# A change to a kernel

A Trainium2 kernel in Tile for eight cores. Each change is traced through the code before it is run; then its result is given, and at the end why.

## The inputs

From the reference program:

~~~python
D_MODEL = 1024
BATCH = 1
SEQ = 512
DEPTH = 1
SB_HEADS = 8
SB_HEAD_DIM = 64
SB_WIDTH = SB_HEADS * SB_HEAD_DIM
SB_BLOCK = 128
POOL_WINDOWS = (2, 4, 8, 16)
POOL_GROUPS = 4
POOL_GROUP_DIM = 64
POOL_WIDTH = POOL_GROUPS * POOL_GROUP_DIM
GM_GROUPS = 4
GM_GROUP_DIM = 64
GM_WIDTH = GM_GROUPS * GM_GROUP_DIM
GM_CHUNK = 128
N_BRANCH = 3
D_FF = 4 * D_MODEL
RMS_EPS = 1e-6
IN_SIZES = (SB_WIDTH, SB_WIDTH, SB_WIDTH, POOL_WIDTH, GM_WIDTH, GM_WIDTH, N_BRANCH * D_MODEL)
D_IN = sum(IN_SIZES)
IN_SPLITS = tuple(int(s) for s in np.cumsum(IN_SIZES)[:-1])
kernel_name = "hybrid_stickbreak_pool_gmlp_block"
_drawn_inputs = setup_float32
def setup_float32(seed: int = 0) -> dict:
    key = jax.random.key(0)
    ks = jax.random.split(key, 18)
    def nrm(k, shape, scale):
        return jax.random.normal(k, shape, jnp.float32) * scale
    def gain(k, shape):
        return 1.0 + 0.05 * jax.random.normal(k, shape, jnp.float32)
    return {
        "x": nrm(ks[0], (BATCH, SEQ, D_MODEL), 1.0),
        "w_in": nrm(ks[1], (DEPTH, D_MODEL, D_IN), D_MODEL ** -0.5),
        "w_pool": nrm(ks[2], (DEPTH, POOL_GROUPS, POOL_GROUP_DIM, POOL_GROUP_DIM), POOL_GROUP_DIM ** -0.5),
        "pool_scale": gain(ks[3], (DEPTH, POOL_WIDTH)),
        "gm_gain": gain(ks[4], (DEPTH, GM_WIDTH)),
        "w_spatial": nrm(ks[5], (DEPTH, GM_GROUPS, GM_CHUNK, GM_CHUNK), GM_CHUNK ** -0.5),
        "b_spatial": gain(ks[6], (DEPTH, GM_GROUPS, GM_CHUNK)),
        "w_br_sb": nrm(ks[7], (DEPTH, SB_WIDTH, D_MODEL), SB_WIDTH ** -0.5),
        "w_br_pool": nrm(ks[8], (DEPTH, POOL_WIDTH, D_MODEL), POOL_WIDTH ** -0.5),
        "w_br_gm": nrm(ks[9], (DEPTH, GM_WIDTH, D_MODEL), GM_WIDTH ** -0.5),
        "w_out": nrm(ks[10], (DEPTH, D_MODEL, D_MODEL), D_MODEL ** -0.5),
        "g_mix_pre": gain(ks[11], (DEPTH, D_MODEL)),
        "g_mix_post": gain(ks[12], (DEPTH, D_MODEL)),
        "g_ff_pre": gain(ks[13], (DEPTH, D_MODEL)),
        "g_ff_post": gain(ks[14], (DEPTH, D_MODEL)),
        "w_ff_in": nrm(ks[15], (DEPTH, D_MODEL, D_FF), D_MODEL ** -0.5),
        "w_ff_out": nrm(ks[16], (DEPTH, D_FF, D_MODEL), D_FF ** -0.5),
    }
def setup_float32(seed=0):
    import zlib
    import numpy as np
    out = dict(_drawn_inputs(seed))
    spreads = {}
    factors = {'gm_gain': 4.758, 'b_spatial': 3.078}
    for name, (base, spread) in spreads.items():
        noise = np.random.default_rng([zlib.crc32(name.encode()), seed]).standard_normal(out[name].shape)
        drawn = base * np.exp(spread * noise) if base else spread * noise
        out[name] = __import__('jax').numpy.asarray(drawn.astype(out[name].dtype))
    for name, factor in factors.items():
        out[name] = (out[name] * factor).astype(out[name].dtype)
    return out
def setup_inputs():
    return {k: jnp.asarray(v).astype(jnp.bfloat16) for k, v in setup_float32(0).items()}
~~~

## The kernel

This version passes the check below.

~~~python
import numpy as np
import ml_dtypes
from concourse import mybir, bass
from concourse import replica_groups as rg
BF = mybir.dt.bfloat16
F32 = mybir.dt.float32
AF = mybir.ActivationFunctionType
OP = mybir.AluOpType
ET = mybir.EngineType
GROUPS = [list(range(8))]
EPS = 1e-6
S8 = ("core_a", "core_b", "hbm")
LNSET = "natural_log_exp_and_others"
GESET = "gelu_apprx_tanh_and_others"
def input_shard_spec():
    return {
        "x": (None, S8, None),
        "w_spatial": (None, None, "hbm", None),
        "b_spatial": (None, None, "hbm"),
        "w_br_sb": (None, None, S8),
        "w_br_pool": (None, None, S8),
        "w_br_gm": (None, None, S8),
        "w_out": (None, S8, None),
        "w_ff_in": (None, None, S8),
        "w_ff_out": (None, S8, None),
    }
def pool_bands():
    b = np.zeros((2, 80, 4, 64), np.float32)
    for v in range(2):
        for g in range(4):
            w = 2 ** (g + 1)
            for t in range(64):
                n = min(t + 1, w) if v == 0 else w
                b[v, t + 17 - w:t + 17, g, t] = 1.0 / n
                b[v, t + 16, g, t] -= 1.0
    return b.astype(ml_dtypes.bfloat16)
def kernel(tc, ins, outs):
    nc = tc.nc
    with tc.sbuf_pool(name="sb", bufs=1) as sb, tc.psum_pool(name="ps", bufs=1) as pp:
        with tc.manual_schedule(engines={ET.PE, ET.Activation, ET.DVE, ET.SP}):
            body(tc, nc, ins, outs[0], sb, pp)
def body(tc, nc, ins, out, sb, pp):
    V, A, G, T, SP = nc.vector, nc.scalar, nc.gpsimd, nc.tensor, nc.sync
    def bank(i, shape, dt=F32):
        return pp.tile(shape, dt, tag=f"b{i}", name=f"b{i}")
    def st(shape, dt, name):
        return sb.tile(shape, dt, name=name)
    def mm(out, lhsT, rhs, start, stop):
        return T.matmul(out, lhsT, rhs, start=start, stop=stop, skip_group_check=True)
    def after(load, dep):
        tc.add_manual_dep(load.ins, dep.ins.name, mybir.DependencyInfo(mybir.DependencyClass.Sync, mybir.DependencyReason.DATA), reason="order")
    def gather(dst, src, pat, stream, **kw):
        with tc.collective(replica_groups=GROUPS, shared_outs=[dst], sems=1, stream=stream) as cc:
            inc = cc.remote_dma_broadcast_einops(dst, src, remote_sem=cc.sems[0], **pat, **kw)
            cc.wait_inc(cc.sems[0], inc, acquire=[dst])
        return cc.last_trigger
    gr1 = st([8, 128], BF, "gr1")
    A.dma_start(out=gr1[:], in_=ins["g_mix_pre"][0].rearrange("(k p) -> k p", p=128))
    A.preload_act_table_set(LNSET)
    xs = st([64, 1024], BF, "xs")
    SP.dma_start(out=xs[:], in_=ins["x"][0])
    wr = ins["w_in"][0].rearrange("(k p) n -> p k n", p=128)
    wqk = st([128, 8, 128], BF, "wqk")
    wv = st([128, 8, 64], BF, "wv")
    wuv = st([128, 8, 512], BF, "wuv")
    SP.dma_start(out=wuv[:, 0:4], in_=wr[:, 0:4, 1792:2304])
    SP.dma_start(out=wuv[:, 4:8], in_=wr[:, 4:8, 1792:2304])
    pid = nc.partition_id()
    SP.dma_start(out=wqk[:, :, 0:64], in_=wr[:, :, bass.ds(pid * 64, 64)])
    SP.dma_start(out=wqk[:, :, 64:128], in_=wr[:, :, bass.ds(pid * 64 + 512, 64)])
    gr = st([20, 128], BF, "gr")
    for i, nm in enumerate(("g_mix_post", "g_ff_pre")):
        SP.dma_start(out=gr[8 * i:8 * i + 8], in_=ins[nm][0].rearrange("(k p) -> k p", p=128))
    for i, nm in enumerate(("pool_scale", "gm_gain")):
        SP.dma_start(out=gr[16 + 2 * i:18 + 2 * i], in_=ins[nm][0].rearrange("(k p) -> k p", p=128))
    wsp = st([64, 4, 128], BF, "wsp")
    bd = st([128, 2, 128], BF, "bd")
    bb = st([128, 2, 64], BF, "bb")
    ident = st([128, 128], BF, "ident")
    dum = st([128, 512], BF, "dum")
    V.memset(dum[:], 0.0)
    pdum = bank(4, [128, 512])
    def dummies(n, b=None):
        p = pdum if b is None else bank(b, [128, 512])
        for i in range(n):
            mm(p[:], dum[:, 0:128], dum[:], True, True)
    G.memset(ident[:], 0.0)
    G.affine_select(out=ident[:], in_=ident[:], compare_op=OP.not_equal, fill=1.0, base=0, pattern=[[-1, 128]], channel_multiplier=1)
    epst = st([128, 1], F32, "epst")
    V.memset(epst[:], 4 * EPS)
    negm = st([128, 128], BF, "negm")
    G.memset(negm[:], 0.0)
    G.affine_select(out=negm[:], in_=negm[:], compare_op=OP.is_gt, fill=-1e30, base=0, pattern=[[1, 128]], channel_multiplier=-1)
    negu = st([128, 128], BF, "negu")
    G.memset(negu[:], -1.0)
    G.affine_select(out=negu[:], in_=negu[:], compare_op=OP.is_ge, fill=0.0, base=0, pattern=[[-1, 128]], channel_multiplier=1)
    causal = st([64, 192], BF, "causal")
    G.memset(causal[:], 1.0)
    G.affine_select(out=causal[:], in_=causal[:], compare_op=OP.is_ge, fill=0.0, base=-64, pattern=[[1, 192]], channel_multiplier=-1)
    nones = st([128, 128], BF, "nones")
    V.memset(nones[:], -1.0)
    ones = st([128, 128], BF, "ones")
    V.memset(ones[:], 1.0)
    hT = st([128, 8, 528], BF, "hT")
    V.memset(hT[:, :, 0:16], 0.0)
    qT = st([128, 512], BF, "qT")
    kT = st([128, 512], BF, "kT")
    vz = st([128, 4, 128], BF, "vz")
    ss2 = st([64, 2], F32, "ss2")
    scr = st([64, 1024], BF, "scr")
    A.activation(scr[:, 0:512], xs[:, 0:512], AF.Square, accum_out=ss2[:, 0:1])
    V.scalar_tensor_tensor(out=scr[:, 512:1024], in0=xs[:, 512:1024], scalar=1.0 / 1024, in1=xs[:, 512:1024], op0=OP.mult, op1=OP.mult, accum_out=ss2[:, 1:2])
    pg1 = bank(1, [128, 8], BF)
    dummies(3)
    T.transpose(pg1[:], gr1[:], ident[0:8, 0:8])
    g1 = st([128, 8], F32, "g1")
    V.tensor_scalar(out=ss2[:, 1:2], in0=ss2[:, 1:2], scalar1=EPS, scalar2=None, op0=OP.add)
    eps1 = st([64, 1], F32, "eps1")
    V.memset(eps1[:], EPS)
    rsx = st([64, 1], F32, "rsx")
    A.activation(rsx[:], ss2[:, 0:1], AF.Ln, bias=ss2[:, 1:2], scale=1.0 / 1024)
    A.activation(rsx[:], rsx[:], AF.Exp, scale=-0.5)
    A.preload_act_table_set(GESET)
    pw = bank(6, [64, 2, 4, 64], BF)
    V.tensor_copy(g1[:], pg1[:])
    dg = st([64, 64], BF, "dg")
    V.tensor_scalar(out=dg[:], in0=ident[0:64, 0:64], scalar1=rsx[:], scalar2=None, op0=OP.mult)
    px = [bank(b, [128, 4, 64]) for b in (0, 7)]
    for k in range(8):
        mm(px[k // 4][:, k % 4], xs[:, 128 * k:128 * k + 128], dg[:], True, True)
    dummies(1)
    hsr = st([128, 8, 64], BF, "hsr")
    for c in range(4):
        s = slice(2 * c, 2 * c + 2)
        ev1 = V.tensor_tensor(hsr[:, s], px[c // 2][:, 2 * (c % 2):2 * (c % 2) + 2], g1[:, s].unsqueeze(2).to_broadcast([128, 2, 64]), OP.mult)
        trig = gather(hT[:, s, 16:528], hsr[:, s], dict(repeat="R p k f -> S p k (R f)"), f"h{c}")
    ev = st([128, 2, 8, 256], BF, "ev")
    V.memset(qT[64:128], 0.0)
    V.memset(kT[64:128], 0.0)
    V.memset(bd[:], 0.0)
    V.memset(vz[:], 0.0)
    wp = st([128, 8, 256], BF, "wp")
    after(SP.dma_start(out=wv[:], in_=wr[:, :, bass.ds(pid * 64 + 1024, 64)]), ev1)
    SP.dma_start(out=wsp[:], in_=ins["w_spatial"][0].rearrange("g t p -> t g p"))
    SP.dma_start(out=wp[:], in_=wr[:, :, 1536:1792])
    for h in range(2):
        SP.dma_start(out=bb[64 * h:64 * h + 64],
                     in_=ins["b_spatial"][0].rearrange("(t h) s -> h t s", h=2)[h].partition_broadcast(64))
        SP.dma_start(out=bd[64 * h:64 * h + 64, :, 64 * h:64 * h + 64],
                     in_=ins["w_pool"][0].rearrange("(t h) c d -> h c t d", h=2)[h])
    pband = st([80, 4, 64], BF, "pband")
    bands = nc.inline_tensor(pool_bands())
    SP.dma_start(out=pband[:], in_=bands[bass.ds((pid + 7) // 8, 1)].rearrange("v s g t -> s (v g) t"))
    wg = st([128, 3, 8, 128], BF, "wg")
    hp = st([128, 8, 80], BF, "hp")
    with tc.issue_after(trig.ins):
        G.tensor_copy(hp[:, :, 16:80], hsr[:])
    puv = bank(2, [128, 128 + 256])
    pu, pvv = puv[:, 0:128], puv[0:64, 128:384]
    mm(pu[:, 0:64], wuv[:, 0, 0:128], hsr[:, 0], True, False)
    for k in range(8):
        mm(pvv, hsr[:, k], wuv[:, k, 256:512], False, k == 7)
    for k in range(8):
        for t in range(2):
            if k or t:
                mm(pu[:, 64 * t:64 * t + 64], wuv[:, k, 128 * t:128 * t + 128], hsr[:, k], False, k == 7)
    pgv = bank(5, [128, 20], BF)
    T.transpose(pgv[:], gr[:], ident[0:20, 0:20])
    pxo = bank(1, [128, 8, 64], BF)
    for k in range(8):
        T.transpose(pxo[:, k], xs[:, 128 * k:128 * k + 128], ident[0:64, 0:64])
    gu = st([128, 128], F32, "gu")
    gvv = st([64, 256], F32, "gvv")
    A.activation(gvv[:], pvv, AF.Gelu_apprx_tanh)
    A.activation(gu[:], pu, AF.Gelu_apprx_tanh)
    A.preload_act_table_set(LNSET)
    sv = st([64, 1], F32, "sv")
    scv = st([64, 256], F32, "scv")
    V.scalar_tensor_tensor(out=scv[:], in0=gvv[:], scalar=1.0, in1=gvv[:], op0=OP.mult, op1=OP.mult, accum_out=sv[:])
    rsv = st([64, 1], F32, "rsv")
    A.activation(rsv[:], sv[:], AF.Ln, bias=eps1[:], scale=1.0 / 256)
    A.activation(rsv[:], rsv[:], AF.Exp, scale=-0.5)
    pq = [bank(7, [128, 256]), bank(0, [128, 256])]
    order = [(k, i) for k in range(6) for i in (1, 0)] + [(6, 1), (7, 1), (6, 0), (7, 0)]
    for k, i in order:
        mm(pq[i][:], wqk[:, k], hT[:, k, 16 + 256 * i:272 + 256 * i], k == 0, k == 7)
    A.activation(qT[0:64, 256:512], pq[1][0:64], AF.Copy, scale=0.125)
    V.tensor_copy(kT[0:64, 256:512], pq[1][64:128])
    A.activation(qT[0:64, 0:256], pq[0][0:64], AF.Copy, scale=0.125)
    kev = V.tensor_copy(kT[0:64, 0:256], pq[0][64:128])
    vn = st([64, 256], BF, "vn")
    vop = V.tensor_scalar(out=vn[:], in0=gvv[:], scalar1=rsv[:], scalar2=None, op0=OP.mult)
    vall = st([64, 8, 256], BF, "vall")
    gather(vall[:], vn[:], dict(repeat="R p f -> S p R f"), "vn")
    V.tensor_copy(hp[:, :, 0:16], hT[:, :, bass.ds(pid * 64, 16)])
    vch = st([64, 2, 256], BF, "vch")
    after(SP.dma_start(out=wg[:, 2], in_=wr[:, :, bass.ds(pid * 128 + 2304 + 2048, 128)]), vop)
    gvec = st([128, 20], F32, "gvec")
    V.tensor_copy(gvec[:], pgv[:])
    gpost, g2, psc, gmgain = gvec[:, 0:8], gvec[:, 8:16], gvec[:, 16:18], gvec[:, 18:20]
    xo = st([128, 8, 64], BF, "xo")
    V.tensor_copy(xo[:], pxo[:])
    gpg2 = st([128, 8], F32, "gpg2")
    V.tensor_tensor(gpg2[:], gpost, g2, OP.mult)
    xg2 = st([128, 8, 64], F32, "xg2")
    G.tensor_tensor(xg2[:], xo[:], g2.unsqueeze(2).to_broadcast([128, 8, 64]), OP.mult)
    G.tensor_copy(vch[:], vall[:, bass.ds((pid // 2) * 2, 2)])
    units = {0: [(2, 256, 512, 0), (3, 384, 512, 256)],
             1: [(1, 256, 512, 0), (0, 256, 512, 256)],
             2: [(0, 0, 256, 0), (1, 128, 256, 256)]}
    width = {0: 384, 1: 512, 2: 384}
    z = {}
    E = st([128, 3, 512], F32, "E")
    L = st([128, 3, 512], BF, "L")
    at = st([128, 3, 512], BF, "at")
    for b in range(3):
        z[b] = bank(3 + b, [128, width[b]])
        first = True
        for (j, t0, t1, o) in units[b]:
            mm(z[b][:, o:o + t1 - t0], kT[:, 128 * j:128 * j + 128], qT[:, t0:t1], first, False)
            first = False
            if t0 <= 128 * j < t1:
                oo = o + 128 * j - t0
                mm(z[b][:, oo:oo + 128], ident[:], negm[:], False, False)
    def softplus(b):
        w = width[b]
        A.activation(E[:, b, 0:w], z[b][:], AF.Exp)
        A.activation(E[:, b, 0:w], E[:, b, 0:w], AF.Ln, bias=1.0)
        return V.scalar_tensor_tensor(out=L[:, b, 0:w], in0=E[:, b, 0:w], scalar=44.0, in1=z[b][:], op0=OP.min, op1=OP.max)
    def prob(b):
        A.activation(at[:, b, 0:width[b]], z[b][:], AF.Exp)
    wvp = bank(1, [128, 4, 64])
    for n in range(4):
        for k in range(8):
            mm(wvp[:, n], hT[:, k, 16 + 128 * n:144 + 128 * n], wv[:, k], n == 0 and k == 0, k == 7)
    wst = st([64, 2, 4, 64], BF, "wst")
    softplus(0)
    V.tensor_copy(vz[:, :, 0:64], wvp[:])
    after(SP.dma_start(out=wg[:, 0], in_=wr[:, :, bass.ds(pid * 128 + 2304, 128)]), kev)
    SP.dma_start(out=wg[:, 1], in_=wr[:, :, bass.ds(pid * 128 + 2304 + 1024, 128)])
    mm(z[0][:, 256:384], negu[:], L[:, 0, 256:384], False, True)
    mm(z[0][:, 128:256], nones[:], L[:, 0, 256:384], False, False)
    mm(z[0][:, 0:256], negu[:], L[:, 0, 0:256], False, True)
    for m in range(2):
        for g in range(4):
            T.transpose(pw[:, m, g], wsp[:, g, 64 * m:64 * m + 64], ident[0:64, 0:64])
    softplus(1)
    for m in range(2):
        V.tensor_tensor(wst[:, m], pw[:, m], causal[:, bass.ds((pid % 2) * 64 + 64 - 64 * m, 64)].unsqueeze(1).to_broadcast([64, 4, 64]), OP.mult)
    softplus(2)
    prob(0)
    ppl = bank(0, [80, 256])
    def pproj(k0, k1):
        for k in range(k0, k1):
            mm(ppl[:], hp[:, k], wp[:, k], k == 0, k == 7)
    pproj(0, 4)
    for (o, own) in ((0, False), (256, True)):
        mm(z[1][:, o + 128:o + 256], nones[:], L[:, 0, 256:384], False, False)
        mm(z[1][:, o:o + 256], nones[:], L[:, 0, 0:256], False, False)
        if own:
            mm(z[1][:, o:o + 256], nones[:], L[:, 1, 0:256], False, False)
        mm(z[1][:, o:o + 256], negu[:], L[:, 1, o:o + 256], False, True)
    prob(1)
    pproj(4, 8)
    pmx = bank(2, [128, 2, 64])
    for g in range(4):
        q = slice(64 * (g % 2), 64 * (g % 2) + 64)
        for m in range(2):
            mm(pmx[q, g // 2], vch[:, m, 64 * g:64 * g + 64], wst[:, m, g], g < 2 and m == 0, m == 1)
    gm_ = st([128, 2, 64], F32, "gm_")
    gmt = st([128, 2, 64], BF, "gmt")
    V.tensor_tensor(gm_[:], pmx[:], gmgain.unsqueeze(2).to_broadcast([128, 2, 64]), OP.mult)
    V.tensor_tensor(gm_[:], gm_[:], bb[:], OP.add)
    V.tensor_tensor(gmt[:].rearrange("p t f -> p (t f)"), gm_[:].rearrange("p t f -> p (t f)"), gu[:], OP.mult)
    opg = st([128, 4, 512], BF, "opg")
    gather(opg[:, 2:4], gmt[:], dict(repeat="R p t f -> S p t (R f)"), "gm")
    P = st([80, 256], BF, "P")
    pmb = st([128, 2, 64], BF, "pmb")
    mm(z[2][:, 256:384], negu[:], L[:, 2, 256:384], False, True)
    mm(z[2][:, 128:256], nones[:], L[:, 2, 256:384], False, False)
    mm(z[2][:, 0:256], negu[:], L[:, 2, 0:256], False, True)
    prob(2)
    A.preload_act_table_set(GESET)
    def halves(ap):
        return ap.rearrange("p k (r h f) -> p k h r f", h=2, f=32)
    hTv = halves(hT[:, :, 16:528])
    th = st([128, 2, 3, 256], BF, "th")
    sg = st([128, 3, 256], F32, "sg")
    mg = st([128, 2, 3, 256], BF, "mg")
    mT = st([128, 2, 256], BF, "mT")
    pg, br = {}, {}
    def gate(hf, b, bk, ks=(0, 8)):
        if ks[0] == 0:
            pg[hf, b] = bank(bk, [128, 8, 32])
        for k in range(*ks):
            mm(pg[hf, b][:], wg[:, b, k], hTv[:, k, hf], k == 0, k == 7)
        if ks[1] == 8:
            p = pg[hf, b][:].rearrange("p r f -> p (r f)")
            if hf == 0:
                A.activation(th[:, hf, b], p, AF.Tanh, scale=0.5)
            else:
                A.activation(sg[:, b], p, AF.Exp, scale=-1.0)
    def sigmoid(b, part=None):
        if part != 1:
            A.activation(sg[:, b], sg[:, b], AF.Ln, bias=1.0)
        if part != 0:
            A.activation(th[:, 1, b], sg[:, b], AF.Exp, scale=-1.0)
    po = bank(1, [128, 512])
    oT = st([64, 512], BF, "oT")
    osb = st([128, 4, 512], BF, "osb")
    pat_o = dict(repeat="R (p c) f -> S (R p) c f", sizes={"c": 4})
    mm(po[:, 256:512], vz[:, 2], at[:, 0, 0:256], True, False)
    mm(po[:, 384:512], vz[:, 3], at[:, 0, 256:384], False, False)
    mm(po[:, 256:512], vz[:, 1], at[:, 1, 0:256], False, False)
    mm(po[:, 256:512], vz[:, 0], at[:, 1, 256:512], False, True)
    oev0 = V.tensor_copy(oT[:, 256:512], po[0:64, 256:512])
    V.tensor_copy(P[:], ppl[:])
    gather(osb[:, :, 256:512], oT[:, 256:512], pat_o, "oa")
    gate(0, 2, 6, (0, 4))
    mm(po[:, 0:256], vz[:, 0], at[:, 2, 0:256], False, False)
    mm(po[:, 128:256], vz[:, 1], at[:, 2, 256:384], False, True)
    oev = V.tensor_copy(oT[:, 0:256], po[0:64, 0:256])
    gather(osb[:, :, 0:256], oT[:, 0:256], pat_o, "ob")
    pwin = bank(2, [128, 2, 64])
    for g in range(4):
        mm(pwin[64 * (g % 2):64 * (g % 2) + 64, g // 2], P[:, 64 * g:64 * g + 64], pband[:, g], g < 2, True)
    V.tensor_copy(pmb[:], pwin[:])
    gate(0, 2, 6, (4, 8))
    pl = bank(2, [128, 2, 64])
    for t in range(2):
        mm(pl[:, t], bd[:, t], pmb[:, t], t == 0, True)
    plm = st([128, 2, 64], BF, "plm")
    ple = V.tensor_tensor(plm[:], pl[:], psc.unsqueeze(2).to_broadcast([128, 2, 64]), OP.mult)
    gather(opg[:, 0:2], plm[:], dict(repeat="R p t f -> S p t (R f)"), "pl")
    wbs = st([128, 4, 128], BF, "wbs")
    wbp = st([128, 4, 128], BF, "wbp")
    wo = st([128, 1024], BF, "wo")
    gfb = st([128, 256], BF, "gfb")
    SP.dma_start(out=wbp[:, 2:4], in_=ins["w_br_gm"][0].rearrange("(t p) n -> p t n", p=128))
    after(SP.dma_start(out=wbs[:], in_=ins["w_br_sb"][0].rearrange("(P c) n -> P c n", c=4)), oev0)
    after(SP.dma_start(out=wbp[:, 0:2], in_=ins["w_br_pool"][0].rearrange("(t p) n -> p t n", p=128)), oev)
    SP.dma_start(out=wo[:], in_=ins["w_out"][0])
    gfsrc = ins["g_ff_post"][0].rearrange("(q c) -> q c", q=4)
    SP.dma_start(out=gfb[:], in_=gfsrc.partition_broadcast(32))
    w1 = st([128, 8, 512], BF, "w1")
    w2 = st([128, 4, 1024], BF, "w2")
    w1r = ins["w_ff_in"][0].rearrange("(k p) n -> p k n", p=128)
    w2r = ins["w_ff_out"][0].rearrange("(m p) n -> p m n", p=128)
    def load_w1(ks, dep):
        for k in ks:
            ld = SP.dma_start(out=w1[:, 2 * k:2 * k + 2], in_=w1r[:, 2 * k:2 * k + 2])
            if k == ks[0]:
                after(ld, dep)
    def load_w2(ks, dep=None):
        for k in ks:
            ld = SP.dma_start(out=w2[:, k], in_=w2r[:, k])
            if dep is not None and k == ks[0]:
                after(ld, dep)
    load_w1((0, 1), ple)
    quad = st([128, 128], F32, "quad")
    qtab = nc.inline_tensor(np.kron(np.eye(32), np.ones((4, 4))).astype(np.float32))
    SP.dma_start(out=quad[:], in_=qtab[:])
    osv, opv = halves(osb[:]), halves(opg[:])
    def branch(hf, b, bk):
        br[hf, b] = bank(bk, [128, 8, 32])
        nk = 4 if b == 0 else 2
        for k in range(nk):
            lhs = wbs[:, k] if b == 0 else wbp[:, 2 * (b - 1) + k]
            rhs = osv[:, k, hf] if b == 0 else opv[:, 2 * (b - 1) + k, hf]
            mm(br[hf, b][:], lhs, rhs, k == 0, k == nk - 1)
    def gating(hf, b):
        V.scalar_tensor_tensor(out=mg[:, hf, b], in0=th[:, hf, b], scalar=1.0 if hf == 0 else 2.0, in1=br[hf, b][:].rearrange("p r f -> p (r f)"),
                               op0=OP.add if hf == 0 else OP.mult, op1=OP.mult)
    def merge(hf):
        gating(hf, 2)
        gating(hf, 0)
        V.tensor_tensor(mg[:, hf, 2], mg[:, hf, 2], mg[:, hf, 0], OP.add)
        gating(hf, 1)
        V.tensor_tensor(mT[:, hf], mg[:, hf, 1], mg[:, hf, 2], OP.add)
    yo = st([128, 2, 8, 256], BF, "yo")
    ry = st([128, 2, 8, 8, 32], BF, "ry")
    a2a = dict(rearrange="R p n (S f) -> S p R n f")
    sq = st([128, 2, 8, 32], BF, "sq")
    yg = st([128, 2, 8, 32], F32, "yg")
    ygg = st([128, 2, 8, 32], F32, "ygg")
    rs = st([128, 2, 32], F32, "rs")
    hs = st([128, 2, 8, 32], BF, "hs")
    h2 = st([128, 2, 8, 256], BF, "h2")
    py, pss = {}, {}
    def yproj(hf, banks):
        for i in range(4):
            pn = bank(banks[i], [128, 2, 256])
            for n in (2 * i, 2 * i + 1):
                mm(pn[:, n % 2], wo[:, 128 * n:128 * n + 128], mT[:, hf], n % 2 == 0, True)
            ns = slice(2 * i, 2 * i + 2)
            if i % 2 == 0:
                A.activation(yo[:, hf, ns], pn[:], AF.Copy)
            else:
                e = V.tensor_copy(yo[:, hf, ns], pn[:])
            gather(ry[:, hf, :, ns], yo[:, hf, ns], a2a, f"y{hf}{i}")
        return e
    def ysum(hf, i, bk, cs=(0, 1)):
        if cs[0] == 0:
            py[hf, i] = bank(bk, [128, 4, 32])
        for c in cs:
            for r in range(8):
                mm(py[hf, i][:, 2 * c:2 * c + 2], ident[:], ry[:, hf, r, 4 * i + 2 * c:4 * i + 2 * c + 2], c == 0 and r == 0, r == 7)
        if cs[-1] == 0:
            return
        h = slice(4 * i, 4 * i + 4)
        A.activation(sq[:, hf, h], py[hf, i][:], AF.Square)
        V.tensor_tensor(ygg[:, hf, h], py[hf, i][:], gpg2[:, h].unsqueeze(2).to_broadcast([128, 4, 32]), OP.mult)
    yt = st([128, 4, 8, 32], BF, "yt")
    yt2 = st([128, 2, 8, 32], BF, "yt2")
    ys = st([128, 8, 32], F32, "ys")
    def ysum_v(hf, i):
        h = slice(4 * i, 4 * i + 4)
        py[hf, i] = ys[:, h]
        V.tensor_tensor(yt[:, :, h], ry[:, hf, 0:4, h], ry[:, hf, 4:8, h], OP.add)
        V.tensor_tensor(yt2[:, :, h], yt[:, 0:2, h], yt[:, 2:4, h], OP.add)
        V.tensor_tensor(ys[:, h], yt2[:, 0, h], yt2[:, 1, h], OP.add)
        A.activation(sq[:, hf, h], py[hf, i], AF.Square)
    def ystat(hf, bk):
        pss[hf] = bank(bk, [128, 32])
        for n in range(8):
            mm(pss[hf][:], ones[:], sq[:, hf, n], n == 0, n == 7)
        A.activation(rs[:, hf], pss[hf][:], AF.Ln, bias=epst[:], scale=1.0 / 1024)
        A.activation(rs[:, hf], rs[:, hf], AF.Exp, scale=-0.5)
    def hidden(hf):
        if hf == 1:
            V.tensor_tensor(ygg[:, 1], ys[:], gpg2[:].unsqueeze(2).to_broadcast([128, 8, 32]), OP.mult)
        f = slice(32 * hf, 32 * hf + 32)
        rsb = rs[:, hf].unsqueeze(1).to_broadcast([128, 4, 32])
        hh = [slice(0, 4), slice(4, 8)]
        for s in hh:
            V.tensor_tensor(ygg[:, hf, s], ygg[:, hf, s], rsb, OP.mult)
        for c, s in enumerate(hh):
            V.tensor_tensor(hs[:, hf, s], ygg[:, hf, s], xg2[:, s, f], OP.add)
            gather(h2[:, hf, s], hs[:, hf, s], dict(repeat="R p k f -> S p k (R f)"), f"d{hf}{c}")
    x2 = st([128, 2, 2, 32, 4], BF, "x2")
    x2n = st([128, 2, 256], BF, "x2n")
    s2 = st([128, 2], F32, "s2")
    ev2 = st([128, 2], F32, "ev2")
    v2 = st([128, 2], F32, "v2")
    scr2 = st([128, 256], F32, "scr2")
    def residual(hf):
        f = slice(32 * hf, 32 * hf + 32)
        rsb = rs[:, hf].unsqueeze(1).to_broadcast([128, 8, 32])
        for i in range(2):
            h = slice(4 * i, 4 * i + 4)
            V.tensor_tensor(yg[:, hf, h], py[hf, i][:] if hf == 0 else py[hf, i], gpost[:, h].unsqueeze(2).to_broadcast([128, 4, 32]), OP.mult)
        V.tensor_tensor(yg[:, hf], yg[:, hf], rsb, OP.mult)
        V.tensor_tensor(x2[:, hf].rearrange("p j f q -> p q j f"), yg[:, hf].rearrange("p (q j) f -> p q j f", j=2), xo[:, :, f].rearrange("p (q j) f -> p q j f", j=2), OP.add)
    def xnat(hf, bk):
        px2 = bank(bk, [128, 2, 128], BF)
        for j in range(2):
            T.transpose(px2[:, j], x2[:, hf, j].rearrange("p f q -> p (f q)"), ident[:])
        V.tensor_copy(x2n[:, hf], px2[:].rearrange("p j f -> p (j f)"))
    hid = st([128, 2, 4, 256], BF, "hid")
    rl = st([128, 2, 4, 256], BF, "rl")
    ph = {}
    def ff1(hf, b, hooks=()):
        ph[hf] = [bank(i, [128, 2, 256]) for i in b]
        order = [(k, m) for k in range(4) for m in range(4)] + [(k, m) for mp in range(2) for k in range(4, 8) for m in (2 * mp, 2 * mp + 1)]
        hooks = dict(hooks)
        for i, (k, m) in enumerate(order):
            mm(ph[hf][m // 2][:, m % 2], w1[:, k, 128 * m:128 * m + 128], h2[:, hf, k], k == 0 and m % 2 == 0, k == 7)
            if i + 1 in hooks:
                hooks[i + 1]()
    def relu(hf, i):
        relu_a(hf, i)
        relu_v(hf, i)
    def relu_a(hf, i):
        A.activation(rl[:, hf, 2 * i:2 * i + 2], ph[hf][i][:], AF.Relu)
    def relu_v(hf, i):
        V.tensor_tensor(hid[:, hf, 2 * i:2 * i + 2], rl[:, hf, 2 * i:2 * i + 2], rl[:, hf, 2 * i:2 * i + 2], OP.mult)
    gate(0, 0, 7)
    branch(0, 2, 3)
    gate(0, 1, 0, (0, 4))
    branch(0, 0, 4)
    gate(0, 1, 0, (4, 8))
    A.preload_act_table_set(LNSET)
    branch(0, 1, 5)
    merge(0)
    gate(1, 2, 1, (0, 6))
    dep = yproj(0, (2, 6, 7, 0))
    load_w1((2, 3), dep)
    load_w2((0, 1))
    gate(1, 2, 1, (6, 8))
    sigmoid(2)
    gate(1, 0, 3, (0, 6))
    ysum(0, 0, 4, (0,))
    gate(1, 0, 3, (6, 8))
    ysum(0, 0, 4, (1,))
    branch(1, 2, 1)
    ysum(0, 1, 2)
    sigmoid(0)
    branch(1, 0, 7)
    gating(1, 2)
    ystat(0, 0)
    gate(1, 1, 5)
    gating(1, 0)
    G.tensor_tensor(mg[:, 1, 2], mg[:, 1, 2], mg[:, 1, 0], OP.add)
    hidden(0)
    branch(1, 1, 6)
    dummies(3, 0)
    sigmoid(1)
    gating(1, 1)
    V.tensor_tensor(mT[:, 1], mg[:, 1, 1], mg[:, 1, 2], OP.add)
    def hook0():
        dep = yproj(1, (3, 5, 1, 6))
        load_w2((2, 3), dep)
    ff1(0, (7, 0), ((8, hook0), (24, lambda: relu_a(0, 0))))
    spid = SP.partition_id()
    ysum_v(1, 0)
    relu_v(0, 0)
    relu_a(0, 1)
    ysum_v(1, 1)
    relu_v(0, 1)
    yp0 = st([128, 2, 8, 32, 4], BF, "yp0")
    yp1 = st([128, 2, 2, 8, 16, 4], BF, "yp1")
    rec0 = st([128, 2, 8, 128], BF, "rec0")
    rec1 = st([128, 2, 2, 8, 64], BF, "rec1")
    pf = {}
    sf = st([128, 2, 2], F32, "sf")
    fg = st([128, 2, 2, 128], F32, "fg")
    ff = st([128, 2], F32, "ff")
    e2e = dict(rearrange="R p (S x) -> S p R x")
    def collect(hf, sl):
        own, others = ev[sl, hf, 0], ev[sl, hf, 1:8]
        with tc.collective(replica_groups=GROUPS, shared_outs=[others], sems=1, stream=f"f{hf}{sl.start}") as cc:
            for arm in tc.SwitchCoreId([ET.Pool]):
                rank = arm.logical % 8
                node = arm.node_id_4
                def phys(r):
                    return rg.logical_to_physical_core_id(arm.logical - rank + r, node)
                if rank:
                    peer = rg.CoreAddress.from_physical(phys(0))
                    cc.remote_dma(ev[sl, hf, rank], own, remote_sem=cc.sems[0], pid=peer.pnc, routing_id=peer.rid,
                                  dma_engine_mask=rg.get_dma_mask_from_physical(arm.pa.phys, phys(0)))
                else:
                    cc.wait_entry_barrier(synchronizes=[others])
                    total = sum(rg.get_dma_mask_from_physical(phys(r), arm.pa.phys).bit_count() for r in range(1, 8))
                    cc.wait_inc(cc.sems[0], total, acquire=[others])
    ov = out[0].rearrange("(r h s) (q j) -> h (s q) r j", r=8, h=2, q=4)
    ALL = slice(0, 128)
    def evac(eng, dst, pn, f):
        o, i = dst.rearrange("p s f q -> p q s f"), pn[:].rearrange("p q (s f) -> p q s f", f=f)
        if eng is V:
            return V.tensor_copy(o, i)
        else:
            return A.activation(o, i, AF.Copy)
    def ff2a(j, banks, engs, hook=None):
        pn = [bank(b, [128, 2, 256]) for b in banks]
        order = [(qp, m) for mp in range(2) for qp in range(2) for m in (2 * mp, 2 * mp + 1)] if j == 0 else [(qp, m) for qp in range(2) for m in range(4)]
        for qp, m in order:
            for q in range(2):
                n = 4 * qp + 2 * q + j
                mm(pn[qp][:, q], w2[:, m, 128 * n:128 * n + 128], hid[:, 0, m], m == 0 and q == 0, m == 3)
            if m == 3:
                evac(engs[qp], yp0[:, j, :, :, 2 * qp:2 * qp + 2], pn[qp], 32)
            if (qp, m) == (1, 1) and hook:
                hook()
        gather(rec0[:, j], yp0[:, j].rearrange("p s f q -> p (s f q)"), e2e, f"e{j}")
    def ff2b_mm(c, j, pn, b, w, ms):
        for m in ms:
            for q in range(w):
                n = 2 * (b * w + q) + j
                mm(pn[:, q], w2[:, m, 128 * n:128 * n + 128], hid[:, 1, m].rearrange("p (r f) -> p r f", f=32)[:, :, 16 * c:16 * c + 16],
                   m == 0 and q == 0, m == 3)
    def ff2b_send(c, j):
        return gather(rec1[:, c, j], yp1[:, c, j].rearrange("p s f q -> p (s f q)"), e2e, f"e{c}{j}")
    def ff2b(c, j, banks, engs):
        w = 4 // len(banks)
        for b in range(len(banks)):
            pn = bank(banks[b], [128, w, 128])
            ff2b_mm(c, j, pn, b, w, range(4))
            evac(engs[b], yp1[:, c, j, :, :, b * w:b * w + w], pn, 16)
        return ff2b_send(c, j)
    fs1 = st([128, 2, 4, 128], BF, "fs1")
    fs = st([128, 2, 2, 128], BF, "fs")
    def ffpre(j):
        V.tensor_tensor(fs1[:, j], rec0[:, j, 0:4], rec0[:, j, 4:8], OP.add)
        V.tensor_tensor(fs[:, j], fs1[:, j, 0:2], fs1[:, j, 2:4], OP.add)
    def ffsum(hf, j, bk, sl, src, n):
        p = bank(bk, [128, 128])
        for r in range(n):
            mm(p[sl], src[:, r], ident[:], r == 0, r == n - 1)
        A.activation(scr2[sl, 0:128], p[sl], AF.Square, accum_out=sf[sl, hf, j:j + 1])
        V.tensor_tensor(fg[sl, hf, j], p[sl], gfb[sl, 128 * j:128 * j + 128], OP.mult)
    def sq2(hf):
        A.activation(scr2[:], x2n[:, hf], AF.Square, accum_out=s2[:, hf:hf + 1])
    def stat2(bk):
        ps2 = bank(bk, [128, 2])
        mm(ps2[:], quad[:], s2[:], True, True)
        V.tensor_scalar(out=v2[:], in0=ps2[:], scalar1=1.0 / 1024, scalar2=EPS, op0=OP.mult, op1=OP.add)
        V.scalar_tensor_tensor(out=ev2[:], in0=v2[:], scalar=EPS, in1=v2[:], op0=OP.mult, op1=OP.mult)
    def final0(hf, sl, bk):
        psf = bank(bk, [128, 1])
        for j in range(2):
            mm(psf[sl], quad[sl, sl], sf[sl, hf, j:j + 1], j == 0, j == 1)
        A.activation(ff[sl, hf:hf + 1], psf[sl], AF.Ln, bias=ev2[sl, hf:hf + 1], scale=1.0 / 1024)
        A.activation(ff[sl, hf:hf + 1], ff[sl, hf:hf + 1], AF.Exp, scale=-0.5)
        V.scalar_tensor_tensor(out=ev[sl, hf, 0], in0=fg[sl, hf].rearrange("p j i -> p (j i)"), scalar=ff[sl, hf:hf + 1], in1=x2n[sl, hf], op0=OP.mult, op1=OP.add)
    def final1(hf, sl, engs, last):
        with tc.issue_after(last.ins):
            collect(hf, sl)
        n = 8 // len(engs)
        with tc.If(spid == 0):
            for i, eng in enumerate(engs):
                eng.dma_start(out=ov[hf, sl, n * i:n * i + n], in_=ev[sl, hf, n * i:n * i + n])
    C0, C1 = slice(0, 64), slice(64, 128)
    def hooks():
        ystat(1, 3)
        hidden(1)
    ff2a(0, (1, 6), (A, V), hooks)
    residual(0)
    ff2a(1, (3, 5), (A, V))
    def hook1():
        xnat(0, 4)
        ffpre(0)
        residual(1)
    def hook2():
        sq2(0)
        ffsum(0, 0, 2, ALL, fs[:, 0], 2)
        ffpre(1)
    def hook3():
        xnat(1, 4)
    ff1(1, (7, 0), ((4, hook1), (12, hook2), (20, hook3), (24, lambda: relu(1, 0))))
    sq2(1)
    relu(1, 1)
    pn0, pn1 = bank(3, [128, 4, 128]), bank(5, [128, 4, 128])
    ff2b_mm(0, 0, pn0, 0, 4, (0, 1))
    stat2(4)
    ffsum(0, 1, 6, ALL, fs[:, 1], 2)
    ff2b_mm(0, 1, pn1, 0, 4, (0, 1))
    ff2b_mm(0, 0, pn0, 0, 4, (2, 3))
    evac(V, yp1[:, 0, 0], pn0, 16)
    ff2b_send(0, 0)
    final0(0, ALL, 1)
    ff2b_mm(0, 1, pn1, 0, 4, (2, 3))
    evac(A, yp1[:, 0, 1], pn1, 16)
    last = ff2b_send(0, 1)
    final1(0, ALL, (SP,), last)
    ff2b(1, 0, (0,), (V,))
    last = ff2b(1, 1, (1, 3), (A, V))
    ffsum(1, 0, 4, C0, rec1[:, 0, 0], 8)
    ffsum(1, 1, 6, C0, rec1[:, 0, 1], 8)
    ffsum(1, 0, 2, C1, rec1[:, 1, 0], 8)
    final0(1, C0, 7)
    final1(1, C0, (SP,), last)
    ffsum(1, 1, 5, C1, rec1[:, 1, 1], 8)
    final0(1, C1, 0)
    final1(1, C1, (SP,), last)
~~~

## The check

Each version is built for the chip and then run in the instruction-level simulator with its race detector on. The run must end, and the outputs must be finite and agree with the reference within bounds. A version can fail by a data race, a semaphore race, a deadlock, NaN or inf, wrong values, a read of memory that it has not written, or a refusal by the build. The simulator fills memory that was never written with NaN and refuses most reads of bytes that still belong to an earlier tile. Tile gives a tile its slot at its first write; tiles of one tag take their slots in the order in which the code first writes them, while other ready work may be reordered; a deadlock over slots is found when the kernel is built.

## Change 1, to the kernel above

~~~diff
--- before.py
+++ after.py
@@ -413,11 +413,13 @@
     yt = st([128, 4, 8, 32], BF, "yt")
     yt2 = st([128, 2, 8, 32], BF, "yt2")
     ys = st([128, 8, 32], F32, "ys")
-    def ysum_v(hf, i):
+    def ysum_v(hf, i, hook=None):
         h = slice(4 * i, 4 * i + 4)
         py[hf, i] = ys[:, h]
         V.tensor_tensor(yt[:, :, h], ry[:, hf, 0:4, h], ry[:, hf, 4:8, h], OP.add)
         V.tensor_tensor(yt2[:, :, h], yt[:, 0:2, h], yt[:, 2:4, h], OP.add)
+        if hook:
+            hook()
         V.tensor_tensor(ys[:, h], yt2[:, 0, h], yt2[:, 1, h], OP.add)
         A.activation(sq[:, hf, h], py[hf, i], AF.Square)
     def ystat(hf, bk):
@@ -443,7 +445,7 @@
     ev2 = st([128, 2], F32, "ev2")
     v2 = st([128, 2], F32, "v2")
     scr2 = st([128, 256], F32, "scr2")
-    def residual(hf):
+    def residual(hf, V):
         f = slice(32 * hf, 32 * hf + 32)
         rsb = rs[:, hf].unsqueeze(1).to_broadcast([128, 8, 32])
         for i in range(2):
@@ -460,20 +462,23 @@
     rl = st([128, 2, 4, 256], BF, "rl")
     ph = {}
     def ff1(hf, b, hooks=()):
-        ph[hf] = [bank(i, [128, 2, 256]) for i in b]
-        order = [(k, m) for k in range(4) for m in range(4)] + [(k, m) for mp in range(2) for k in range(4, 8) for m in (2 * mp, 2 * mp + 1)]
+        w = 4 // len(b)
+        ph[hf] = [bank(i, [128, w, 256]) for i in b]
+        order = [(k, m) for k in range(4) for m in range(4)] + [(k, m) for mp in range(len(b)) for k in range(4, 8) for m in range(w * mp, w * mp + w)]
         hooks = dict(hooks)
         for i, (k, m) in enumerate(order):
-            mm(ph[hf][m // 2][:, m % 2], w1[:, k, 128 * m:128 * m + 128], h2[:, hf, k], k == 0 and m % 2 == 0, k == 7)
+            mm(ph[hf][m // w][:, m % w], w1[:, k, 128 * m:128 * m + 128], h2[:, hf, k], k == 0 and m % w == 0, k == 7)
             if i + 1 in hooks:
                 hooks[i + 1]()
     def relu(hf, i):
         relu_a(hf, i)
         relu_v(hf, i)
     def relu_a(hf, i):
-        A.activation(rl[:, hf, 2 * i:2 * i + 2], ph[hf][i][:], AF.Relu)
+        w = 4 // len(ph[hf])
+        A.activation(rl[:, hf, w * i:w * i + w], ph[hf][i][:], AF.Relu)
     def relu_v(hf, i):
-        V.tensor_tensor(hid[:, hf, 2 * i:2 * i + 2], rl[:, hf, 2 * i:2 * i + 2], rl[:, hf, 2 * i:2 * i + 2], OP.mult)
+        w = 4 // len(ph[hf])
+        V.tensor_tensor(hid[:, hf, w * i:w * i + w], rl[:, hf, w * i:w * i + w], rl[:, hf, w * i:w * i + w], OP.mult)
     gate(0, 0, 7)
     branch(0, 2, 3)
     gate(0, 1, 0, (0, 4))
@@ -510,13 +515,13 @@
     def hook0():
         dep = yproj(1, (3, 5, 1, 6))
         load_w2((2, 3), dep)
+        residual(0, G)
     ff1(0, (7, 0), ((8, hook0), (24, lambda: relu_a(0, 0))))
     spid = SP.partition_id()
     ysum_v(1, 0)
     relu_v(0, 0)
     relu_a(0, 1)
-    ysum_v(1, 1)
-    relu_v(0, 1)
+    ysum_v(1, 1, lambda: relu_v(0, 1))
     yp0 = st([128, 2, 8, 32, 4], BF, "yp0")
     yp1 = st([128, 2, 2, 8, 16, 4], BF, "yp1")
     rec0 = st([128, 2, 8, 128], BF, "rec0")
@@ -526,22 +531,7 @@
     fg = st([128, 2, 2, 128], F32, "fg")
     ff = st([128, 2], F32, "ff")
     e2e = dict(rearrange="R p (S x) -> S p R x")
-    def collect(hf, sl):
-        own, others = ev[sl, hf, 0], ev[sl, hf, 1:8]
-        with tc.collective(replica_groups=GROUPS, shared_outs=[others], sems=1, stream=f"f{hf}{sl.start}") as cc:
-            for arm in tc.SwitchCoreId([ET.Pool]):
-                rank = arm.logical % 8
-                node = arm.node_id_4
-                def phys(r):
-                    return rg.logical_to_physical_core_id(arm.logical - rank + r, node)
-                if rank:
-                    peer = rg.CoreAddress.from_physical(phys(0))
-                    cc.remote_dma(ev[sl, hf, rank], own, remote_sem=cc.sems[0], pid=peer.pnc, routing_id=peer.rid,
-                                  dma_engine_mask=rg.get_dma_mask_from_physical(arm.pa.phys, phys(0)))
-                else:
-                    cc.wait_entry_barrier(synchronizes=[others])
-                    total = sum(rg.get_dma_mask_from_physical(phys(r), arm.pa.phys).bit_count() for r in range(1, 8))
-                    cc.wait_inc(cc.sems[0], total, acquire=[others])
+    evo = st([128, 2, 256], BF, "evo")
     ov = out[0].rearrange("(r h s) (q j) -> h (s q) r j", r=8, h=2, q=4)
     ALL = slice(0, 128)
     def evac(eng, dst, pn, f):
@@ -559,7 +549,7 @@
                 mm(pn[qp][:, q], w2[:, m, 128 * n:128 * n + 128], hid[:, 0, m], m == 0 and q == 0, m == 3)
             if m == 3:
                 evac(engs[qp], yp0[:, j, :, :, 2 * qp:2 * qp + 2], pn[qp], 32)
-            if (qp, m) == (1, 1) and hook:
+            if (qp, m) == (0, 3) and hook:
                 hook()
         gather(rec0[:, j], yp0[:, j].rearrange("p s f q -> p (s f q)"), e2e, f"e{j}")
     def ff2b_mm(c, j, pn, b, w, ms):
@@ -582,12 +572,13 @@
     def ffpre(j):
         V.tensor_tensor(fs1[:, j], rec0[:, j, 0:4], rec0[:, j, 4:8], OP.add)
         V.tensor_tensor(fs[:, j], fs1[:, j, 0:2], fs1[:, j, 2:4], OP.add)
-    def ffsum(hf, j, bk, sl, src, n):
-        p = bank(bk, [128, 128])
-        for r in range(n):
-            mm(p[sl], src[:, r], ident[:], r == 0, r == n - 1)
-        A.activation(scr2[sl, 0:128], p[sl], AF.Square, accum_out=sf[sl, hf, j:j + 1])
-        V.tensor_tensor(fg[sl, hf, j], p[sl], gfb[sl, 128 * j:128 * j + 128], OP.mult)
+    def ffsum(hf, js, bk, sl, src, n):
+        p = bank(bk, [128, len(js), 128])
+        for i, j in enumerate(js):
+            for r in range(n):
+                mm(p[sl, i], src(j)[:, r], ident[:], i == 0 and r == 0, r == n - 1)
+        A.activation(scr2[sl, 0:128 * len(js)], p[sl].rearrange("p j c -> p (j c)"), AF.Square, accum_out=sf[sl, hf, js[-1]:js[-1] + 1])
+        V.tensor_tensor(fg[sl, hf, js[0]:js[-1] + 1], p[sl], gfb[sl, 128 * js[0]:128 * js[-1] + 128].rearrange("p (j c) -> p j c", c=128), OP.mult)
     def sq2(hf):
         A.activation(scr2[:], x2n[:, hf], AF.Square, accum_out=s2[:, hf:hf + 1])
     def stat2(bk):
@@ -595,60 +586,56 @@
         mm(ps2[:], quad[:], s2[:], True, True)
         V.tensor_scalar(out=v2[:], in0=ps2[:], scalar1=1.0 / 1024, scalar2=EPS, op0=OP.mult, op1=OP.add)
         V.scalar_tensor_tensor(out=ev2[:], in0=v2[:], scalar=EPS, in1=v2[:], op0=OP.mult, op1=OP.mult)
-    def final0(hf, sl, bk):
+    def final0(hf, sl, bk, js):
         psf = bank(bk, [128, 1])
-        for j in range(2):
-            mm(psf[sl], quad[sl, sl], sf[sl, hf, j:j + 1], j == 0, j == 1)
+        for j in js:
+            mm(psf[sl], quad[sl, sl], sf[sl, hf, j:j + 1], j == js[0], j == js[-1])
         A.activation(ff[sl, hf:hf + 1], psf[sl], AF.Ln, bias=ev2[sl, hf:hf + 1], scale=1.0 / 1024)
         A.activation(ff[sl, hf:hf + 1], ff[sl, hf:hf + 1], AF.Exp, scale=-0.5)
-        V.scalar_tensor_tensor(out=ev[sl, hf, 0], in0=fg[sl, hf].rearrange("p j i -> p (j i)"), scalar=ff[sl, hf:hf + 1], in1=x2n[sl, hf], op0=OP.mult, op1=OP.add)
-    def final1(hf, sl, engs, last):
-        with tc.issue_after(last.ins):
-            collect(hf, sl)
-        n = 8 // len(engs)
+        V.scalar_tensor_tensor(out=evo[sl, hf], in0=fg[sl, hf].rearrange("p j i -> p (j i)"), scalar=ff[sl, hf:hf + 1], in1=x2n[sl, hf], op0=OP.mult, op1=OP.add)
+    def final1(hf, sl):
+        gather(ev[sl, hf], evo[sl, hf], dict(repeat="R p f -> S p R f"), f"f{hf}{sl.start}")
         with tc.If(spid == 0):
-            for i, eng in enumerate(engs):
-                eng.dma_start(out=ov[hf, sl, n * i:n * i + n], in_=ev[sl, hf, n * i:n * i + n])
+            SP.dma_start(out=ov[hf, sl], in_=ev[sl, hf])
     C0, C1 = slice(0, 64), slice(64, 128)
     def hooks():
         ystat(1, 3)
         hidden(1)
     ff2a(0, (1, 6), (A, V), hooks)
-    residual(0)
     ff2a(1, (3, 5), (A, V))
     def hook1():
         xnat(0, 4)
         ffpre(0)
-        residual(1)
+        residual(1, V)
+        sq2(0)
     def hook2():
-        sq2(0)
-        ffsum(0, 0, 2, ALL, fs[:, 0], 2)
+        relu(1, 0)
         ffpre(1)
     def hook3():
         xnat(1, 4)
-    ff1(1, (7, 0), ((4, hook1), (12, hook2), (20, hook3), (24, lambda: relu(1, 0))))
+        relu(1, 1)
+    ff1(1, (7, 0, 1, 2), ((4, hook1), (20, hook2), (24, hook3), (28, lambda: relu(1, 2))))
+    relu(1, 3)
     sq2(1)
-    relu(1, 1)
     pn0, pn1 = bank(3, [128, 4, 128]), bank(5, [128, 4, 128])
-    ff2b_mm(0, 0, pn0, 0, 4, (0, 1))
-    stat2(4)
-    ffsum(0, 1, 6, ALL, fs[:, 1], 2)
-    ff2b_mm(0, 1, pn1, 0, 4, (0, 1))
-    ff2b_mm(0, 0, pn0, 0, 4, (2, 3))
+    ff2b_mm(0, 0, pn0, 0, 4, (0, 1, 2))
+    ff2b_mm(0, 1, pn1, 0, 4, (0, 1, 2))
+    ff2b_mm(0, 0, pn0, 0, 4, (3,))
     evac(V, yp1[:, 0, 0], pn0, 16)
     ff2b_send(0, 0)
-    final0(0, ALL, 1)
-    ff2b_mm(0, 1, pn1, 0, 4, (2, 3))
+    ff2b_mm(0, 1, pn1, 0, 4, (3,))
     evac(A, yp1[:, 0, 1], pn1, 16)
-    last = ff2b_send(0, 1)
-    final1(0, ALL, (SP,), last)
+    ff2b_send(0, 1)
+    stat2(4)
+    ffsum(0, (0, 1), 6, ALL, lambda j: fs[:, j], 2)
     ff2b(1, 0, (0,), (V,))
-    last = ff2b(1, 1, (1, 3), (A, V))
-    ffsum(1, 0, 4, C0, rec1[:, 0, 0], 8)
-    ffsum(1, 1, 6, C0, rec1[:, 0, 1], 8)
-    ffsum(1, 0, 2, C1, rec1[:, 1, 0], 8)
-    final0(1, C0, 7)
-    final1(1, C0, (SP,), last)
-    ffsum(1, 1, 5, C1, rec1[:, 1, 1], 8)
-    final0(1, C1, 0)
-    final1(1, C1, (SP,), last)
+    final0(0, ALL, 4, (1,))
+    ff2b(1, 1, (1, 3), (A, V))
+    final1(0, ALL)
+    ffsum(1, (0, 1), 6, C0, lambda j: rec1[:, 0, j], 8)
+    ffsum(1, (0,), 2, C1, lambda j: rec1[:, 1, j], 8)
+    final0(1, C0, 7, (1,))
+    final1(1, C0)
+    ffsum(1, (1,), 5, C1, lambda j: rec1[:, 1, j], 8)
+    final0(1, C1, 4, (0, 1))
+    final1(1, C1)
~~~

### Trace

1. The hunks in order.
- `ysum_v` gains a hook between the `yt2` and `ys` adds.
- `residual` takes its engine as a parameter named `V`.
- `ff1`, `relu_a`, `relu_v` use `w = 4 // len(b)` columns per bank.
- `hook0` gains `residual(0, G)`; the later `residual(0)` goes. This touches `py[0, i]`, `yg`, `rs`, `xo`, `x2`.
- `relu_v(0, 1)` moves inside `ysum_v(1, 1)`.
- `collect` is removed; a new tile `evo` [128, 2, 256] bf16 appears.
- The `ff2a` hook fires at `(0, 3)` instead of `(1, 1)`.
- `ffsum` takes a tuple `js`; its PSUM tile is [128, len(js), 128].
- `final0` takes `js` and writes `evo`; `final1` uses `gather` into `ev`.
- The tail is reordered; `ff1(1, ...)` uses banks 7, 0, 1, 2.

2. `residual(0, G)`: which engine and which memory do the operands have? In `body`, `G` is `nc.gpsimd`. Inside `residual(hf, V)` the parameter shadows the outer `V`, so each `V.tensor_tensor` of that call issues on GpSimd. The first line is:

`V.tensor_tensor(yg[:, hf, h], py[hf, i][:] if hf == 0 else py[hf, i], gpost[:, h]..., OP.mult)`

For `hf == 0`, `i == 0` the first input is `py[0, 0][:]`. That entry is set in `ysum`: `py[hf, i] = bank(bk, [128, 4, 32])`, and `bank` returns `pp.tile(...)` from `tc.psum_pool`. The calls are `ysum(0, 0, 4, (0,))`, which gives `py[0, 0]` in tag `b4`, and `ysum(0, 1, 2)`, which gives `py[0, 1]` in tag `b2`.

3. Is `py[0, i]` rebound to an SBUF view before `hook0` runs? The only other assignment is `py[hf, i] = ys[:, h]` in `ysum_v`. It is called as `ysum_v(1, 0)` and `ysum_v(1, 1, ...)`, with `hf == 1`, after `ff1(0, ...)` returns. `hook0` fires after matmul 8 of `ff1(0, (7, 0), ...)`. The keys `(0, 0)` and `(0, 1)` therefore still name PSUM tiles. The Trainium skill, "PSUM — Partial Sum Buffer", states that GpSimd can neither read nor write PSUM and that any GpSimd instruction with a PSUM operand fails the BIR verifier of the compiler back end. The call names `nc.gpsimd` directly, so no engine choice is left open. Both trips, `i = 0` (tag `b4`) and `i = 1` (tag `b2`), put a PSUM input on GpSimd. This is an operand that the hardware rules forbid, and it is present on every schedule.

4. The lifetime of those two tiles is not the trouble. `hook0` takes banks 3, 5, 1, 6 in `yproj(1, ...)` and `ff1(0)` holds 7 and 0. Tags `b4` and `b2` are next taken by `xnat(0, 4)` and `ff1(1, (7, 0, 1, 2))`, both written later in the code than the reads. `rs[:, 0]` comes from `ystat(0, 0)`, earlier. The other two lines of `residual` use `yg`, `rs`, `xo`, `x2`, all SBUF.

5. `ff1(0, (7, 0))`: `w = 2`, the order is `range(0, 2)` then `range(2, 4)`, identical to the old list. `ff1(1, (7, 0, 1, 2))`: `w = 1`, four tiles [128, 1, 256] fp32 of 1024 bytes per partition, each within a 2 KiB bank. Matmuls 1 to 16 run k = 0..3 over m = 0..3, with `start` at `k == 0` for each bank. Matmuls 17 to 20 finish m = 0, 21 to 24 m = 1, 25 to 28 m = 2, 29 to 32 m = 3. `relu(1, 0)` at 20, `relu(1, 1)` at 24, `relu(1, 2)` at 28 and `relu(1, 3)` after 32 each follow the `k == 7` matmul of their bank. Tag `b1` was last held by `ff2a(0, (1, 6))`, whose `evac` reader is already written. These indices agree.

6. The `ff2a` hook at `(0, 3)`. For `j == 0` the order is (0,0), (0,1), (1,0), (1,1), (0,2), (0,3), (1,2), (1,3), so `(0, 3)` occurs once. `ystat(1, 3)` writes tag `b3` while `b1` and `b6` are open, a separate bank. It reads `sq[:, 1, n]`, written by both `ysum_v` calls. In `ysum_v(1, 1)` the hook's `relu_v(0, 1)` reads `rl[:, 0, 2:4]`, which `relu_a(0, 1)` wrote on the line before the call.

7. `ffsum(0, (0, 1), 6, ALL, ..., 2)`: the tile is [128, 2, 128] fp32, 1024 bytes. Only `i == 0 and r == 0` has `start`. That clears the written-bits of the bank; the `i = 1, r = 0` matmul finds columns 128..255 clear and overwrites, and `r = 1` adds. The Square covers 256 columns into `sf[:, 0, 1]`, and `final0(0, ALL, 4, (1,))` reads just that column. `fs[:, 0]` and `fs[:, 1]` come from `ffpre(0)` in `hook1` and `ffpre(1)` in `hook2`. For `C0`, `js = (0, 1)` writes `sf[0:64, 1, 1]` and `final0(1, C0, 7, (1,))` reads it. For `C1`, two calls write `sf[64:128, 1, 0]` and `sf[64:128, 1, 1]`, and `js = (0, 1)` sums both. Every read column has a writer.

8. Tag `b4` in the tail: `xnat(0)`, `xnat(1)`, `stat2(4)`, `final0(0, ALL, 4)`, `final0(1, C1, 4)`. Each tile's readers are written before the next tile is first written. `stat2` reads both columns of `s2`, from `sq2(0)` in `hook1` and `sq2(1)` after `ff1`. `pn0` and `pn1` (`b3`, `b5`, 2048 bytes each) are evacuated before `ff2b(1, 1, (1, 3))` and `ffsum(..., 5, ...)` reuse the tags.

9. `final1`: the entry barrier, the `wait_inc` and the `issue_after` of `collect` go. In their place `gather` broadcasts `evo[sl, hf]` into `ev[sl, hf]` and ends with `cc.wait_inc(cc.sems[0], inc, acquire=[dst])`, ahead of the SP store that reads `ev[sl, hf]`. `evo[sl, hf]` is written by `final0` first. The streams `f00`, `f10`, `f164` are distinct. The body of `remote_dma_broadcast_einops` is not printed, so its handling of a slice starting at partition 64 is left open. `evo` adds 1024 bytes per partition.

10. Weighing. Steps 4 to 8 close on printed lines, and step 9 leaves one open point that could only show later. Step 3 is certain: `residual(0, G)` gives GpSimd the PSUM tiles `py[0, 0]` and `py[0, 1]` as inputs. The forecast is that the build refuses the kernel at the first `tensor_tensor` of that call, before any simulation.

Verdict before the run: the build refuses it (chance of passing: 2 in 100).

### Result

The version was refused by the build.

~~~text
ValueError: I-775 (InstTensorTensor): ins[0], tensor 'b4_627', is in PSUM, which the Pool engine (nc.gpsimd) cannot read or write, and the compiler refuses it. Issue this instruction on nc.vector or nc.scalar, or give it a tensor in SBUF
~~~

## Trying a fix

Step 3 found this fault: I-775's ins[0], 'b4_627', is `py[0, 0]` in tag `b4`, put on Pool by `residual(0, G)`; `py[0, 1]` in `b2` would follow. Only the two `gpost` products read PSUM, so they need VectorE; the SBUF remainder can stay on GpSimd.

~~~diff
--- before.py
+++ after.py
@@ -451,5 +451,5 @@
         for i in range(2):
             h = slice(4 * i, 4 * i + 4)
-            V.tensor_tensor(yg[:, hf, h], py[hf, i][:] if hf == 0 else py[hf, i], gpost[:, h].unsqueeze(2).to_broadcast([128, 4, 32]), OP.mult)
+            nc.vector.tensor_tensor(yg[:, hf, h], py[hf, i][:] if hf == 0 else py[hf, i], gpost[:, h].unsqueeze(2).to_broadcast([128, 4, 32]), OP.mult)
         V.tensor_tensor(yg[:, hf], yg[:, hf], rsb, OP.mult)
         V.tensor_tensor(x2[:, hf].rearrange("p j f q -> p q j f"), yg[:, hf].rearrange("p (q j) f -> p q j f", j=2), xo[:, :, f].rearrange("p (q j) f -> p q j f", j=2), OP.add)
~~~

Both PSUM reads now issue on VectorE, before `xnat(0, 4)` and `ff1(1, ...)` take tags `b4` and `b2`. GpSimd keeps two operations on `yg`, `rs`, `xo` and `x2`, all SBUF, and no tile is added. The remaining risk is a fault hidden by the refusal, chiefly the new `gather` into `ev[64:128, 1]`, whose source slice starts at partition 64. A pass is likely. Chance of passing: 86 in 100.

The patched version passed the check.

The message names the first of the two `gpost` products; the patch moves both, and the run shows that the refusal is gone and that the check finds no second fault, the `gather` into `ev[64:128, 1]` included; the patched version was not run on a chip. The patch cures the fault. It gives up the move of those two products to GpSimd in `residual(0, G)`; the other two operations stay there. `residual(1, V)` keeps its engine, and no other place needs mending. The products did not strictly need VectorE: the message also allows `nc.scalar`, or an operand in SBUF.

## Why change 1 failed

The deciding rule is that GpSimd cannot read or write PSUM. The message states it, and the Trainium skill, "PSUM — Partial Sum Buffer", agrees. The same read stands in the original kernel, where `V` in `residual` was `nc.vector`, an engine that may read PSUM, so the place of `py` was harmless there.

On a chip. The build refuses this version, so no program exists and nothing reaches a chip.

The trace in hindsight. Steps 2 and 3 decided it: they followed the shadowed `V` to `nc.gpsimd` and showed that `ysum_v` rebinds only keys with `hf == 1`. The message confirms the tag and the engine. Step 9 rested on a left-out body, `remote_dma_broadcast_einops`, and left open its handling of a slice starting at partition 64. The refusal does not test that point; the patched version leaves `final1` unchanged, and it passed the check in the simulator. The trace named no second fault beyond the `b2` trip, which the patch also removes. Step 6 is wrong in one detail: when the hook fires at `(0, 3)`, the code has already written the last matmuls into `b1` and their `evac`, so only the accumulation in `b6` is still open; `b3` is a separate bank either way.

To carry over. When a change moves an instruction to `nc.gpsimd`, whether directly or through an engine parameter of a helper as here, follow each operand of each call, inputs and output, back to its pool. A table such as `py` can hold PSUM tiles under one key and SBUF views under another, so every call needs its own check.
